# A change to a kernel

A Trainium2 kernel in raw Bass. Each change is traced through the code before it is run; then its result is given, and at the end why.

## The inputs

From the reference program:

~~~python
D_MODEL = 1024
BATCH = 1
SEQ = 512
DEPTH = 1
HEAD_DIM = 64
N_HEADS_NSA = 8
N_KV_NSA = 2
G_NSA = N_HEADS_NSA // N_KV_NSA
N_HEADS_SWA = 8
N_KV_SWA = 2
G_SWA = N_HEADS_SWA // N_KV_SWA
D_NSA = N_HEADS_NSA * HEAD_DIM
D_SWA = N_HEADS_SWA * HEAD_DIM
D_MIX = D_NSA + D_SWA
N_HEADS_TOTAL = N_HEADS_NSA + N_HEADS_SWA
KV_NSA = N_KV_NSA * HEAD_DIM
KV_SWA = N_KV_SWA * HEAD_DIM
N_NSA_BRANCHES = 3
IN_SPLITS = (D_NSA,) + (KV_NSA,) * (2 * N_NSA_BRANCHES) + (N_HEADS_NSA * N_NSA_BRANCHES, D_SWA, KV_SWA, KV_SWA)
N_IN = sum(IN_SPLITS)
CMP_LEN = 32
CMP_STRIDE = 16
CMP_HIDDEN = 256
SEL_LEN = 64
SEL_TOPK = 16
SEL_CHUNK = 64
NSA_WINDOW = 512
SWA_WINDOW = 128
BLOCK_Q = 128
N_EXPERTS = 16
N_GROUPS = 4
EXPERTS_PER_GROUP = N_EXPERTS // N_GROUPS
TOP_K = 2
D_EXPERT = 512
EPS = 1e-6
NEG_INF = -1e30
ATTN_SCALE = HEAD_DIM ** -0.5
kernel_name = 'hybrid_nsa_swa_sink_grouped_moe_adaln'
~~~

The reference program's inputs, by name, type and shape:

~~~text
x: float32 [1, 512, 1024]
c: float32 [1, 1024]
w_router: float32 [1024, 16]
ada_w: float32 [1, 1024, 6144]
ada_b: float32 [1, 6144]
norm1_g: float32 [1, 1024]
norm2_g: float32 [1, 1024]
w_in: float32 [1, 1024, 2072]
w_out: float32 [1, 1024, 1024]
nsa_q_gain: float32 [1, 64]
nsa_k_gain: float32 [1, 3, 64]
cmp_pos_k: float32 [1, 32, 64]
cmp_pos_v: float32 [1, 32, 64]
cmp_w1_k: float32 [1, 2048, 256]
cmp_w2_k: float32 [1, 256, 64]
cmp_w1_v: float32 [1, 2048, 256]
cmp_w2_v: float32 [1, 256, 64]
swa_q_gain: float32 [1, 64]
swa_k_gain: float32 [1, 64]
swa_sinks: float32 [1, 8]
beta_nsa: float32 [1, 512]
beta_swa: float32 [1, 512]
moe_w1: float32 [1, 16, 1024, 512]
moe_w3: float32 [1, 16, 1024, 512]
moe_w2: float32 [1, 16, 512, 1024]
~~~

## The kernel

This version passes the check below. Parts that the changes do not touch are left out, as marked.

~~~python
from contextlib import ExitStack
import concourse.bass as bass
from concourse import mybir
ALU = mybir.AluOpType
ACT = mybir.ActivationFunctionType
AX = mybir.AxisListType
F32 = mybir.dt.float32
BF16 = mybir.dt.bfloat16
I32 = mybir.dt.int32
U32 = mybir.dt.uint32
P = 128
T, D = 512, 1024
TT = T // P
KD = D // P
DH = 64
HN, HS, KV = 8, 8, 2
GQ = HN // KV
NK = 32
CMP_LEN, CMP_STRIDE, CMP_HID = 32, 16, 256
NC = (T - CMP_LEN) // CMP_STRIDE + 1
SWA_WINDOW = 128
NE, NG, EPG, DE = 16, 4, 4, 512
EPS = 1e-6
NEG = -1e30
ROUND = 2.0 ** 23
CHUNK = 4096
C_QN, C_KC, C_VC, C_KSL, C_VSL, C_KW, C_VW, C_GATE, C_QS, C_KS, C_VS = (
    0, 512, 640, 768, 896, 1024, 1152, 1280, 1304, 1816, 1944)
N_IN = 2072
KA = 5
W_GROUPS = [(0, 512), (512, 512), (1024, 280), (1304, 512), (1816, 256)]
R_QN, R_QS, R_KSL, R_KW, R_KS, N_R = 0, 8, 16, 18, 20, 22
NSA_UNITS = [[(3, 0, 0, 512, 0)], [(3, 1, 0, 512, 0)],
             [(0, 0, 0, 128, 0), (2, 0, 128, 384, 0)], [(0, 1, 0, 128, 0), (2, 1, 128, 384, 0)],
             [(1, 0, 0, 256, 0), (1, 1, 256, 256, 0)]]
SWA_UNITS = [[(0, 2, 0, 128, 0), (1, 2, 128, 256, 0)], [(2, 2, 0, 256, 128), (3, 2, 256, 256, 256)]]
NU, SU = len(NSA_UNITS), len(SWA_UNITS)
N_UNITS = GQ * (NU + SU)
SWA_SLOT = (0, 2, 3, 4)
BT = 32
NT = P // BT
HB, DN = DE // NT, D // NT
MIN_BLOCKS = 2
MAXB = (2 * T) // BT + MIN_BLOCKS * NE
N_ROWS = -(-(MAXB + 2) * BT // P) * P
def decoder_layer(nc, x, c, w_router, ada_w, ada_b, norm1_g, norm2_g, w_in, w_out, nsa_q_gain, nsa_k_gain,
# ... lines 47 to 51 left out
    with ctx:
        def sb(name, shape, dt=F32):
            return ctx.enter_context(nc.sbuf_tensor(name, shape, dt))
        def sem(name):
            return ctx.enter_context(nc.semaphore(name))
# ... lines 57 to 68 left out
        vrow = sb("vrow", [40, P])
        vcol = sb("vcol", [P, 40])
        gain_row = sb("gain_row", [6, P])
        gain_col = sb("gain_col", [P, 6])
        pos_row = sb("pos_row", [CMP_LEN // 2, 2 * P])
        pos_col = sb("pos_col", [P, CMP_LEN])
        sinks = sb("sinks", [P, HS])
        ident = sb("ident", [P, P])
# ... lines 77 to 88 left out
        def view(at, *shape):
            n = 1
            for d in shape:
                n *= d
            v = att[:, at[0]:at[0] + n]
            at[0] += n
            if len(shape) == 2:
                v = v.rearrange("p (a b) -> p a b", a=shape[0])
            if len(shape) == 3:
                v = v.rearrange("p (a b c) -> p a b c", a=shape[0], b=shape[1])
            return v
# ... lines 100 to 170 left out
        xs = nc.dram_tensor("expert_rows", (N_ROWS, D), F32, kind="Internal").ap()
        wr = sb("wr", [P, KD, NE])
        SLOT = (3, 0, 6)
        def chunk_of(slot, m, k):
            c = SLOT[slot] + m
            return pool_sb[:, c * CHUNK:(c + 1) * CHUNK].rearrange("p (k n) -> p k n", k=k)
        exp_w13 = [pool_sb[:, c * CHUNK:(c + 2) * CHUNK].rearrange("p (m k n) -> p m k n", m=2, k=KD) for c in SLOT]
        exp_w2 = [chunk_of(slot, 2, NT) for slot in range(3)]
        S2 = [ctx.enter_context(nc.psum_tensor(f"score{i}", [P, 2, 512], F32)) for i in range(2)]
        banks = [S2[0][:, 0, :], S2[0][:, 1, :], S2[1][:, 0, :], S2[1][:, 1, :]]
        banks += [ctx.enter_context(nc.psum_tensor(f"bank{i}", [P, 512], F32))[:, :] for i in range(4, 8)]
        s_small = sem("s_small")
        s_c = sem("s_c")
        s_ct = sem("s_ct")
        s_cc = sem("s_cc")
# ... lines 186 to 196 left out
        s_small_t = sem("s_small_t")
        s_cols = sem("s_cols")
        s_ada_used = sem("s_ada_used")
        s_mod = sem("s_mod")
        s_modc = sem("s_modc")
# ... lines 202 to 314 left out
        KSRC = [(C_KSL, R_KSL, 2), (C_KW, R_KW, 3), (C_KS, R_KS, 5)]
        V_COL = {0: C_VSL, 1: C_VW, 2: C_VS}
        def unit_of(u):
            if u < GQ * NU:
                return u // NU, u % NU, NSA_UNITS[u % NU]
            i, j = (u - GQ * NU) // SU, (u - GQ * NU) % SU
            return GQ + i, j, SWA_UNITS[j]
        def slope_of(t, b):
            return slopes_nsa[b * GQ + t] if t < GQ else slopes_swa[b * GQ + t - GQ]
        def slot_of(t):
            return t % 2 if t < GQ else SWA_SLOT[t - GQ]
        def width(segs):
            return segs[-1][2] + segs[-1][3]
        def sq_heads(at0, nh):
            return sqf[:, at0:at0 + TT * nh * DH].rearrange("p (i h d) -> p i h d", i=TT, h=nh)
        block = ctx.enter_context(nc.Block())
        N_ZERO = N_ROWS // P
        def blocks_of(eng, e):
            lo = eng.value_load(block_start[0:1, bass.ds(e, 1)], min_val=0, max_val=MAXB - MIN_BLOCKS)
            hi = eng.value_load(block_start[0:1, bass.ds(e + 1, 1)], min_val=MIN_BLOCKS, max_val=MAXB)
            return lo, hi
        def all_blocks(eng):
            return eng.value_load(block_start[0:1, NE:NE + 1], min_val=MIN_BLOCKS * NE, max_val=MAXB)
        def block_pairs(eng):
            return eng.value_load(block_start[0:1, NE + 1:NE + 2], min_val=MIN_BLOCKS * NE // 2, max_val=MAXB // 2)
        N_SMALL = 16 * (8 + 12)
        def ada1_slot(k, w):
            at = stage[:, k, 0:2 * w] if k < 3 else ring[:, 1, (k - 3) * 2 * KA * P:(k - 3) * 2 * KA * P + 2 * w]
            return at.rearrange("p (s n) -> p s n", s=2)
        def ada1_cols(part):
            return slice(0, KA * P) if part == 0 else slice(KA * P, D)
        X_BANK = (4, 5, 0, 1, 2, 6, 7, 6)
        def pj_bank(g, i):
            return banks[i] if g == 1 else banks[4 + i]
        @block.sync
        def _(sp):
            sp.dma_start(vrow[0:8, :], c.rearrange("a (r n) -> (a r) n", n=P)).then_inc(s_c, 16)
            for i in range(TT):
                sp.dma_start(x_sb[:, i, :], x_t[:, i, :]).then_inc(s_x[i], 16)
            def load_ada1(part, k):
                cols = ada1_cols(part)
                src = ada_t[k, :, 0:2 * D].rearrange("p (s n) -> p s n", s=2)[:, :, cols]
                sp.dma_start(ada1_slot(k, cols.stop - cols.start), src).then_inc(s_ada1[k], 16)
            for k in range(KD):
                load_ada1(0, k)
            for g, (c0, w) in enumerate(W_GROUPS[:2]):
                sp.dma_start(w_stage[:, g, 0:KA, 0:w], win_t[:, 0:KA, c0:c0 + w]).then_inc(s_wa[g], 16)
            for b in range(2):
                half = slice(b * GQ * DH, (b + 1) * GQ * DH)
                sp.dma_start(vrow[24:28, b * DH:(b + 1) * DH], beta_nsa[0, half].rearrange("(i d) -> i d", d=DH)).then_inc(s_small, 16)
                sp.dma_start(vrow[28:32, b * DH:(b + 1) * DH], beta_swa[0, half].rearrange("(i d) -> i d", d=DH)).then_inc(s_small, 16)
            for n, pos in enumerate((cmp_pos_k, cmp_pos_v)):
                sp.dma_start(pos_row[:, n * P:(n + 1) * P], pos[0].rearrange("(l b) d -> l (b d)", b=2)).then_inc(s_small, 16)
            for k in range(KD):
                sp.wait_ge(s_ada_used, k + 1)
# ... lines 370 to 373 left out
            def load_ada(n):
                g, k = n // KD, n % KD
                sp.wait_ge(s_ada_used, max(n + 6, KD + 3))
                sp.dma_start(stage[:, n % 3, :], ada_t[k, :, g * 2048:(g + 1) * 2048]).then_inc(s_ada_w[n % 3], 16)
# ... lines 378 to 380 left out
            for n, (w1, w2) in enumerate(((cmp_w1_k, cmp_w2_k), (cmp_w1_v, cmp_w2_v))):
                sp.dma_start(cmp_w1[:, n * CMP_LEN // 2:(n + 1) * CMP_LEN // 2, :], w1[0].rearrange("(l p) n -> p l n", p=P)).then_inc(s_cw, 16)
                sp.dma_start(cmp_w2[:, 2 * n:2 * n + 2, :], w2[0].rearrange("(b p) n -> p b n", p=P)).then_inc(s_cw, 16)
            sp.dma_start(wr[:], w_router.rearrange("(k p) n -> p k n", p=P)).then_inc(s_wr, 16)
# ... lines 385 to 393 left out
            MOE_W = (moe_w1, moe_w3, moe_w2)
            def load_matrix(e, m):
                done = e_w2[e % 3] if m == 2 else e_w13[e % 3]
                sp.dma_start(chunk_of(e % 3, m, DE // P if m == 2 else KD),
                             MOE_W[m][0, e].rearrange("(k p) n -> p k n", p=P)).then_inc(done, 16)
# ... lines 399 to 417 left out
                load_matrix(e + 3, 2)
            for i in range(TT):
                sp.wait_ge(o_fin, i + 1)
                sp.dma_start(out_t[:, i, :], x_sb[:, i, :]).then_inc(s_out, 16)
            sp.wait_ge(s_out, 16 * TT)
        @block.scalar
        def _(act):
            def step(ins):
                step.n += 1
                ins.then_inc(s_act, 1)
                act.wait_ge(s_act, step.n)
            step.n = 0
            act.dma_start(vrow[8:16, :], norm1_g.rearrange("a (r n) -> (a r) n", n=P)).then_inc(s_small, 16)
            act.dma_start(vrow[16:24, :], norm2_g.rearrange("a (r n) -> (a r) n", n=P)).then_inc(s_small, 16)
            act.wait_ge(s_acc0, 1)
            act.dma_start(acc[0:1, 0, :], ada_b[0:1, 0:2048]).then_inc(s_ada_b0, 16)
            gains = [nsa_q_gain[0:1], nsa_k_gain[0, 0:1], nsa_k_gain[0, 1:2], nsa_k_gain[0, 2:3], swa_q_gain[0:1], swa_k_gain[0:1]]
            for n, g in enumerate(gains):
                for b in range(2):
                    act.dma_start(gain_row[n:n + 1, b * DH:(b + 1) * DH], g).then_inc(s_small, 16)
            act.wait_ge(s_cc, 1)
            nc.scalar.activation(cond_e[:], vcol[:, 0:8], ACT.Exp, scale=-1.0).then_inc(s_ce, 1)
            for i in range(TT):
                act.wait_ge(s_x[i], 16)
                nc.scalar.activation(norm_x[:, i, :], x_sb[:, i, :], ACT.Square, accum_out=ssq[:, i:i + 1]).then_inc(s_ssq, 1)
# ... lines 443 to 448 left out
            def modulated(k, src):
                nc.scalar.activation(featT[:, k, :], src, ACT.Identity, scale=mod_col[:, k:k + 1],
                                     bias=mod_col[:, 8 + k:9 + k]).then_inc(s_u_a, 1)
            act.wait_ge(s_modc, 1)
            for k in range(1, KA, 2):
                act.wait_ge(s_tr, 3 + k)
                modulated(k, banks[X_BANK[k]])
            act.wait_ge(s_modc, 2)
            act.wait_ge(s_raw, 2)
            modulated(KA + 1, featT[:, KA + 1, :])
# ... lines 459 to 461 left out
                    nc.scalar.activation(proj[:, i, c0:c0 + n], pj_bank(g, i)[:, 0:n], ACT.Copy).then_inc(s_pje_a, 1)
                act.wait_ge(s_pje_v, 2 * (g + 1))
                act.wait_ge(s_pje_a, 2 * (g + 1))
                at0, c1, w1 = [(0, C_QN, 512), (0, C_KSL, 128), (512, C_KW, 128), (2048, C_QS, 512), (1024, C_KS, 128)][g]
                if g == 1:
                    act.wait_ge(s_hred, 1)
                nc.scalar.activation(sqf[:, at0:at0 + TT * w1].rearrange("p (i n) -> p i n", i=TT), proj[:, :, c1:c1 + w1],
                                     ACT.Square).then_inc(s_sq, 1)
                if g + 3 < len(W_GROUPS):
                    act.wait_ge(s_pj, (g + 1) * TT)
                    c1, n1 = W_GROUPS[g + 3]
                    act.dma_start(w_stage[:, g % 3, :, 0:n1], win_t[:, :, c1:c1 + n1]).then_inc(s_win[g % 3], 16)
            nc.scalar.activation(gates[:], proj[:, :, C_GATE:C_GATE + 3 * HN], ACT.Exp, scale=-1.0).then_inc(s_gexp, 1)
            for n in range(4):
                act.wait_ge(s_zt, n + 1)
                nc.scalar.activation(zT[0:DH, n, :], banks[2 + n][0:DH, :], ACT.Copy)
                nc.scalar.activation(zT[DH:P, n, 0:T - 1], banks[2 + n][DH:P, 1:T], ACT.Copy).then_inc(s_zT, 1)
            for n in range(3):
                act.wait_ge(s_kt, n + 1)
                nc.scalar.activation(kT[:, n, :], banks[n % 2], ACT.Copy,
                                     scale=gain_col[:, KSRC[n][2]:KSRC[n][2] + 1]).then_inc(s_kT, 1)
            act.wait_ge(s_hid, 1)
            for n in range(2):
                nc.scalar.activation(hid[0:KV * NC, n * CMP_HID:(n + 1) * CMP_HID], banks[4 + n][0:KV * NC, 0:CMP_HID],
                                     ACT.Gelu_apprx_tanh).then_inc(s_gelu, 1)
# ... lines 487 to 494 left out
            for b in range(2):
                half = slice(b * DH, (b + 1) * DH)
                m = nc.scalar.activation(kcBD[half, b * NK:b * NK + NC], banks[6][half, 0:NC], ACT.Copy, scale=gain_col[half, 1:2])
            m.then_inc(s_kcT, 1)
            def queries_T(t):
                act.wait_ge(a_qt, t + 1)
                gain = 0 if t < GQ else 4
                Y = banks[6 + (t if t < GQ else GQ) % 2]
                nc.scalar.activation(qT[:, slot_of(t), :], Y, ACT.Copy, scale=gain_col[:, gain:gain + 1]).then_inc(a_qT, 1)
            def out_T(t):
                last = NU * (t + 1) if t < GQ else GQ * NU + SU * (t - GQ + 1)
                act.wait_ge(a_pv, last)
                O = banks[6 + t % 2]
                nc.scalar.activation(squares[:, t, :], O, ACT.Square)
                nc.scalar.activation(featT[:, t, :], O, ACT.Copy, scale=vcol[:, 24 + t:25 + t]).then_inc(n_o if t < GQ else w_o, 1)
            def exps(u):
                t, j, segs = unit_of(u)
                act.wait_ge(a_m, u + 1)
                for b in range(2):
                    for n, (q, r, off, w, k0) in enumerate(segs):
                        p = probs[:, u % 3, b, off:off + w]
                        m = nc.scalar.activation(p, p, ACT.Exp, scale=-1.0, bias=nmax[:, u % 3, b, n:n + 1],
                                                 accum_out=sums[:, u % 3, b, n:n + 1])
                if t >= GQ:
                    m = nc.scalar.activation(esink[:, u % 3], esink[:, u % 3], ACT.Exp)
                m.then_inc(a_p, 1)
            def evac(u):
                t, j, segs = unit_of(u)
                act.wait_ge(a_t, u + 1)
                if u >= 2:
                    act.wait_ge(a_pv, u - 1)
                nc.scalar.activation(probsT[:, u % 2, 0, 0:width(segs)], banks[4][:, 0:width(segs)], ACT.Copy).then_inc(a_ev_a, 1)
            def cmp_exp(t):
                act.wait_ge(c_m, t + 1)
                for b in range(2):
                    m = nc.scalar.activation(scm[:, :, b, :], scm[:, :, b, :], ACT.Exp, scale=slope_of(t, b))
                m.then_inc(c_e, 1)
            def cmp_T(t):
                act.wait_ge(c_t, t + 1)
                nc.scalar.activation(pcT[0:2 * NK, :], banks[6 + t % 2][0:2 * NK, :], ACT.Copy).then_inc(c_T, 1)
# ... lines 535 to 539 left out
            for u in range(N_UNITS):
                t, j, segs = unit_of(u)
                evac(u)
                if t < GQ - 1 and j == 1:
                    queries_T(t + 1)
                if t == GQ - 1 and j >= 1:
                    queries_T(GQ + j - 1)
                if j == 0 and t > 0:
                    out_T(t - 1)
                    if t < GQ:
                        cmp_T(t)
                if u + 2 < N_UNITS:
                    exps(u + 2)
                if t < GQ - 1 and j == 3:
                    cmp_exp(t + 1)
            out_T(2 * GQ - 1)
            act.wait_ge(o_rs, 1)
            def scaled(j):
                act.wait_ge(o_pj, j + 1)
                if j >= 2:
                    act.wait_ge(o_x, j - 1)
                nc.scalar.activation(o_tmp[:, j % 2, :], banks[2 * (j % 2)], ACT.Copy, scale=orstd[:, j // 2:j // 2 + 1]).then_inc(o_a, 1)
            def squares2(i):
                act.wait_ge(o_x, 2 * i + 2)
                nc.scalar.activation(junk2, x_sb[:, i, :], ACT.Square, accum_out=ssq2[:, i:i + 1]).then_inc(r_sq, 1)
                act.wait_ge(r_sq, i + 1)
            def u2_out(i):
                act.wait_ge(r_tr, i + 1)
                for k in range(4):
                    m = nc.scalar.activation(featT[:, 4 + k, i * P:(i + 1) * P], banks[5 + 2 * (i % 2)][:, k * P:(k + 1) * P],
                                             ACT.Identity, scale=mod_col[:, 20 + k:21 + k], bias=mod_col[:, 28 + k:29 + k])
                m.then_inc(r_ev_a, 1)
            for j in range(2 * TT):
                scaled(j)
                if j % 2 == 1 and j >= 3:
                    squares2((j - 3) // 2)
                if j % 2 == 1 and j >= 5:
                    u2_out((j - 5) // 2)
            squares2(3)
# ... lines 579 to 582 left out
            def xg_load(g):
                act.dma_start(xg, xs[bass.ds(g * BT, BT), :]).then_inc(s_xg, 16)
            def xg_T(g):
                for k in range(3):
                    m = nc.scalar.activation(xgT[:, 5 + k, :], banks[5][:, k * BT:(k + 1) * BT], ACT.Identity,
                                             scale=mod_col[:, 21 + k:22 + k], bias=mod_col[:, 29 + k:30 + k])
                m.then_inc(m_xa, 1)
            def block_of_rows(g):
                act.wait_ge(m_h1, g + 1)
                nc.scalar.activation(silu, banks[0][:, 0:HB], ACT.Silu).then_inc(m_si, 1)
                act.wait_ge(m_xt, g + 2)
                xg_load(g + 2)
                xg_T(g + 1)
                act.wait_ge(m_ht, g + 1)
                nc.scalar.activation(hT, banks[6][:, 0:P], ACT.Copy).then_inc(m_hT, 1)
# ... lines 598 to 609 left out
        def _(pool):
            nc.gpsimd.memset(ident[:], 0.0).then_inc(s_gp, 1)
            nc.gpsimd.memset(acc[:, 0, :], 0.0).then_inc(s_acc0, 1)
            nc.gpsimd.memset(acc[:, 1, :], 0.0).then_inc(s_acc0, 1)
            nc.gpsimd.memset(ones[:], 1.0).then_inc(s_gp, 1)
            nc.gpsimd.memset(minus_half[:], -0.5).then_inc(s_gp, 1)
            pool.wait_ge(s_gp, 3)
            nc.gpsimd.affine_select(out=ident[:], in_=ident[:], compare_op=ALU.not_equal, fill=1.0, base=0,
                                    pattern=[[-1, P]], channel_multiplier=1).then_inc(s_const, 1)
            nc.gpsimd.memset(rowok[:], 1.0)
            nc.gpsimd.memset(zeros_b[:], 0.0)
            nc.gpsimd.iota(strip, pattern=[[1, 512]], base=-384, channel_multiplier=-1, allow_small_or_imprecise_dtypes=True)
            nc.gpsimd.iota(strip_w, pattern=[[1, 256]], base=-128, channel_multiplier=-1, allow_small_or_imprecise_dtypes=True)
            nc.gpsimd.iota(strip_c, pattern=[[-P, TT], [CMP_STRIDE, NK]], base=CMP_LEN - 1, channel_multiplier=-1,
                           allow_small_or_imprecise_dtypes=True).then_inc(s_poolc, 1)
            pool.wait_ge(s_poolc, 1)
            nc.gpsimd.affine_select(out=strip, in_=strip, compare_op=ALU.is_ge, fill=NEG, base=384,
                                    pattern=[[-1, 512]], channel_multiplier=1)
            nc.gpsimd.affine_select(out=strip_w, in_=strip_w, compare_op=ALU.is_ge, fill=NEG, base=P,
                                    pattern=[[-1, 256]], channel_multiplier=1)
            nc.gpsimd.affine_select(out=strip_c, in_=strip_c, compare_op=ALU.is_ge, fill=NEG, base=1 - CMP_LEN,
                                    pattern=[[P, TT], [-CMP_STRIDE, NK]], channel_multiplier=1)
            nc.gpsimd.affine_select(out=rowok[:], in_=rowok[:], compare_op=ALU.is_ge, fill=0.0, base=1 - CMP_LEN,
                                    pattern=[[P, TT]], channel_multiplier=1).then_inc(s_poolc, 1)
            pool.wait_ge(s_poolc, 2)
# ... lines 635 to 679 left out
            def store_rows(y, g, n):
                pool.wait_ge(m_ye, g + 2)
                pool.dma_start(xs[bass.ds(g * BT, BT), :].rearrange("r (h n) -> h r n", h=NT), y).then_inc(s_ys[n], 16)
# ... lines 683 to 691 left out
                for b in range(2):
                    pool.indirect_dma_start(out=yab[:, b, i, :], out_offset=None, in_=xs,
                                            in_offset=bass.IndirectOffsetOnAxis(ap=idx[:, b * TT + i:b * TT + i + 1], axis=0)
                                            ).then_inc(c_g[i], 16)
        @block.vector
        def _(dve):
            def step(ins):
                step.n += 1
                ins.then_inc(s_dve, 1)
                dve.wait_ge(s_dve, step.n)
            step.n = 0
            dve.wait_ge(s_ct, 1)
            nc.vector.tensor_copy(vcol[:, 0:8], banks[7][:, 0:8]).then_inc(s_cc, 1)
            dve.wait_ge(s_ce, 1)
            step(nc.vector.tensor_scalar(cond_e[:], cond_e[:], 1.0, None, ALU.add))
            step(nc.vector.reciprocal(cond_e[:], cond_e[:]))
            dve.wait_ge(s_cc, 1)
            step(nc.vector.tensor_tensor(cond[:], cond_e[:], vcol[:, 0:8], ALU.mult))
            dve.wait_ge(s_small_t, 1)
            nc.vector.tensor_copy(vcol[:, 8:32], banks[0][:, 8:32])
            nc.vector.tensor_copy(gain_col[:], banks[1][:, 0:6])
            nc.vector.tensor_copy(pos_col[:], banks[2][:, 0:CMP_LEN]).then_inc(s_cols, 1)
            dve.wait_ge(s_ssq, TT)
            nc.vector.tensor_scalar(rstd[:], ssq[:], 1.0 / D, EPS, ALU.mult, ALU.add).then_inc(s_ms, 1)
            dve.wait_ge(s_rs, 1)
            for i in range(TT):
                nc.vector.tensor_scalar(norm_x[:, i, :], x_sb[:, i, :], rstd[:, i:i + 1], None, ALU.mult).then_inc(s_nx, 1)
            def ada1(part, k):
                dve.wait_ge(s_ada1[k], 16 * (part + 1))
                if part == 0 and k == 0:
                    dve.wait_ge(s_ada_b0, 16)
                if part + k > 0:
                    dve.wait_ge(s_ada_used, KD * part + k)
                cols = ada1_cols(part)
                a = acc[:, 0, :].rearrange("p (s n) -> p s n", s=2)[:, :, cols]
                nc.vector.scalar_tensor_tensor(out=a, in0=ada1_slot(k, cols.stop - cols.start), scalar=cond[:, k:k + 1],
                                               in1=a, op0=ALU.mult, op1=ALU.add).then_inc(s_ada_used, 1)
            def mod1_columns(k0, k1):
                n = k1 - k0
                nc.vector.scalar_tensor_tensor(out=mod_col[:, k0:k1], in0=banks[3][:, 2 * k0 + n:2 * k1], scalar=1.0, in1=vcol[:, 8 + k0:8 + k1],
                                               op0=ALU.add, op1=ALU.mult)
                nc.vector.tensor_copy(mod_col[:, 8 + k0:8 + k1], banks[3][:, 2 * k0:2 * k0 + n]).then_inc(s_modc, 1)
            for k in range(KD):
                ada1(0, k)
            dve.wait_ge(s_mod, 1)
            mod1_columns(0, KA)
            dve.wait_ge(s_modc, 1)
            for k in range(0, KA, 2):
                dve.wait_ge(s_tr, 3 + k)
                nc.vector.tensor_scalar(featT[:, k, :], banks[X_BANK[k]], mod_col[:, k:k + 1], mod_col[:, 8 + k:9 + k],
                                        ALU.mult, ALU.add).then_inc(s_u_v, 1)
            for k in range(KD):
                ada1(1, k)
            dve.wait_ge(s_mod, 2)
            mod1_columns(KA, KD)
            dve.wait_ge(s_modc, 2)
            dve.wait_ge(s_raw, KD - KA)
            for k in range(KA, KD, 2):
                nc.vector.tensor_scalar(featT[:, k, :], featT[:, k, :], mod_col[:, k:k + 1], mod_col[:, 8 + k:9 + k],
                                        ALU.mult, ALU.add).then_inc(s_u_v, 1)
            def ada(n):
                g, k = n // KD, n % KD
                dve.wait_ge(s_ada_w[n % 3], 16 * ((n - KD - (n - 2) % 3) // 3 + 1))
                if k == 0:
                    if g < 2:
                        dve.wait_ge(s_ada_b, 16)
                    else:
                        dve.wait_ge(s_ada_b2, 16)
                dve.wait_ge(s_ada_used, n + KD)
                nc.vector.scalar_tensor_tensor(out=acc[:, g % 2, :], in0=stage[:, n % 3, :], scalar=cond[:, k:k + 1],
                                               in1=acc[:, g % 2, :], op0=ALU.mult, op1=ALU.add).then_inc(s_ada_used, 1)
            n = KD
            for g, (c0, w) in enumerate(W_GROUPS):
                for i in range(0, TT, 2):
                    dve.wait_ge(s_pj, g * TT + i + 1)
                    nc.vector.tensor_copy(proj[:, i, c0:c0 + w], pj_bank(g, i)[:, 0:w]).then_inc(s_pje_v, 1)
                    if i == 0 and g > 0:
                        dve.wait_ge(s_sq, g)
                        at0, r0, nh = [(0, R_QN, 8), (0, R_KSL, 2), (512, R_KW, 2), (2048, R_QS, 8)][g - 1]
                        nc.vector.tensor_reduce(hstat[:, :, r0:r0 + nh], sq_heads(at0, nh), AX.X, ALU.add).then_inc(s_hred, 1)
                    for _ in range(2):
                        if n < 3 * KD:
                            ada(n)
                            n += 1
                            if n == 2 * KD:
                                dve.wait_ge(s_mod, 3)
                                nc.vector.tensor_copy(gate1_row[:, 0:512], banks[0][:])
                                nc.vector.tensor_copy(gate1_row[:, 512:1024], banks[1][:])
                                nc.vector.tensor_copy(mod_col[:, 24:32], banks[2][:, 0:8]).then_inc(s_modc, 1)
                            if n == 3 * KD:
                                dve.wait_ge(s_mod, 4)
# ... lines 783 to 786 left out
                                nc.vector.scalar_tensor_tensor(
                                    out=mod_col[:, 16:24], in0=banks[2][:, 0:8], scalar=1.0, in1=vcol[:, 16:24],
                                    op0=ALU.add, op1=ALU.mult).then_inc(s_modc, 1)
            dve.wait_ge(s_sq, 5)
            nc.vector.tensor_reduce(hstat[:, :, R_KS:R_KS + 2], sq_heads(1024, 2), AX.X, ALU.add).then_inc(s_hred, 1)
# ... lines 792 to 804 left out
            for n in range(4):
                s2, v = n // KV, n % KV
                for half in range(2):
# ... lines 808 to 810 left out
                    ins = nc.vector.tensor_tensor(blk[:, l0:l0 + CMP_STRIDE // 2, v * NC:(v + 1) * NC], win,
                                                  pos_col[:, l0:l0 + CMP_STRIDE // 2].unsqueeze(2).broadcast_to([P, CMP_STRIDE // 2, NC]),
                                                  ALU.add)
            ins.then_inc(s_blk, 1)
# ... lines 815 to 828 left out
            def chain(ins, sem, base):
                chain.n += 1
                ins.then_inc(sem, 1)
                dve.wait_ge(sem, base + chain.n)
            chain.n = 0
            def ac(ins):
                chain(ins, a_chain, 0)
# ... lines 836 to 841 left out
            def queries(t):
                c0, r0 = (C_QN, R_QN) if t < GQ else (C_QS, R_QS)
                g = t % GQ
                if t >= 2:
                    dve.wait_ge(a_qt, t - 1)
                q = proj[:, :, c0:c0 + HN * DH].rearrange("p i (b g d) -> p i b g d", b=2, g=GQ)[:, :, :, g, :]
                rs = hrstd[:, :, r0:r0 + HN].rearrange("p i (b g) -> p i b g", b=2)[:, :, :, g]
                nc.vector.tensor_tensor(qhat[t % 2].rearrange("p i (b d) -> p i b d", b=2), q,
                                        rs.unsqueeze(3).broadcast_to([P, TT, 2, DH]), ALU.mult).then_inc(a_q, 1)
# ... lines 851 to 891 left out
            def evac(u):
                t, j, segs = unit_of(u)
                dve.wait_ge(a_t, u + 1)
                if u >= 2:
                    dve.wait_ge(a_pv, u - 1)
                nc.vector.tensor_copy(probsT[:, u % 2, 1, 0:width(segs)], banks[5][:, 0:width(segs)]).then_inc(a_ev_v, 1)
            def cmp_masked(t):
                dve.wait_ge(c_s, t + 1)
                if t > 0:
                    dve.wait_ge(c_t, t)
                Y = banks[6 + t % 2][:, 0:TT * 2 * NK].rearrange("p (i b n) -> p i b n", i=TT, b=2)
                ac(nc.vector.tensor_tensor(scm, Y, strip_c.unsqueeze(2).broadcast_to([P, TT, 2, NK]), ALU.add))
                ac(nc.vector.tensor_reduce(cmax[:], scm, AX.X, ALU.max, negate=True))
                nc.vector.tensor_tensor(scm, scm, cmax[:].unsqueeze(3).broadcast_to([P, TT, 2, NK]), ALU.add).then_inc(c_m, 1)
            def cmp_weights(t):
                dve.wait_ge(c_e, t + 1)
                ac(nc.vector.tensor_reduce(cfac[:], scm, AX.X, ALU.add))
                ac(nc.vector.reciprocal(cfac[:], cfac[:]))
                g = gates[:].rearrange("p i (b g c) -> p i b g c", b=2, g=GQ)[:, :, :, t, 0]
                ac(nc.vector.tensor_tensor(cfac[:], cfac[:], g, ALU.mult))
                nc.vector.tensor_tensor(scm, scm, cfac[:].unsqueeze(3).broadcast_to([P, TT, 2, NK]), ALU.mult).then_inc(c_w, 1)
            def add_squares(n):
                if n < GQ:
                    dve.wait_ge(n_o, n + 1)
                else:
                    dve.wait_ge(w_o, n - GQ + 1)
                first = n // GQ * GQ
                add_squares.n += 1
                nc.vector.tensor_tensor(squares[:, first, :], squares[:, first, :], squares[:, n, :], ALU.add).then_inc(o_sq, 1)
                dve.wait_ge(o_sq, add_squares.n)
# ... lines 922 to 928 left out
            for u in range(N_UNITS):
# ... lines 930 to 945 left out
                if t == GQ and j == 1:
                    add_squares(GQ - 1)
                if t > GQ + 1 and j == 1:
                    add_squares(t - 1)
            add_squares(2 * GQ - 1)
# ... lines 951 to 954 left out
            def residual1(j):
                i, h = j // 2, slice((j % 2) * 512, (j % 2 + 1) * 512)
                dve.wait_ge(o_a, j + 1)
                t = o_tmp[:, j % 2, :]
                chain(nc.vector.scalar_tensor_tensor(out=t, in0=banks[2 * (j % 2) + 1], scalar=orstd[:, TT + i:TT + i + 1], in1=t,
                                                     op0=ALU.mult, op1=ALU.add), r_chain, 0)
                chain(nc.vector.tensor_tensor(t, t, gate1_row[:, h], ALU.mult), r_chain, 0)
                nc.vector.tensor_tensor(x_sb[:, i, h], x_sb[:, i, h], t, ALU.add).then_inc(o_x, 1)
            def norm2(i):
                dve.wait_ge(r_sq, i + 1)
                nc.vector.tensor_scalar(rstd2[:, i:i + 1], ssq2[:, i:i + 1], 1.0 / D, EPS, ALU.mult, ALU.add).then_inc(r_ms, 1)
                dve.wait_ge(r_rs, i + 1)
                dve.wait_ge(o_x, 2 * i + 2)
                nc.vector.tensor_scalar(norm_x[:, i, :], x_sb[:, i, :], rstd2[:, i:i + 1], None, ALU.mult).then_inc(r_xh, 1)
            def u2_out(i):
                dve.wait_ge(r_tr, i + 1)
                for k in range(4):
                    m = nc.vector.tensor_scalar(featT[:, k, i * P:(i + 1) * P], banks[4 + 2 * (i % 2)][:, k * P:(k + 1) * P],
                                                mod_col[:, 16 + k:17 + k], mod_col[:, 24 + k:25 + k], ALU.mult, ALU.add)
                m.then_inc(r_ev_v, 1)
            for j in range(2 * TT):
                residual1(j)
                if j % 2 == 1 and j >= 3:
                    norm2((j - 3) // 2)
                if j % 2 == 1 and j >= 5:
                    u2_out((j - 5) // 2)
            norm2(3)
            u2_out(2)
            u2_out(3)
            def ch(ins):
                chain(ins, r_chain, 0)
            def g4(v):
                return v.rearrange("p i (g e) -> p (i g) e", e=EPG)
            def flat(v):
                return v.rearrange("p i g -> p (i g)")
            def over(v, n):
                return v.unsqueeze(2).broadcast_to([P, v.shape[1], n])
# ... lines 992 to 1000 left out
            def first_max(onehot, scores, best, work, count):
                ch(nc.vector.tensor_reduce(best, scores, AX.X, ALU.max))
                ch(nc.vector.tensor_tensor(work, scores, over(best, EPG), ALU.is_equal))
                ch(nc.vector.tensor_tensor(work, work, descend.unsqueeze(1).broadcast_to([P, count, EPG]), ALU.mult))
                ch(nc.vector.tensor_reduce(flat(cmax4)[:, 0:count], work, AX.X, ALU.max))
                ch(nc.vector.tensor_tensor(onehot, work, over(flat(cmax4)[:, 0:count], EPG), ALU.is_equal))
# ... lines 1007 to 1042 left out
            def xg_T(g):
                dve.wait_ge(m_xt, g + 1)
                for k in range(5):
                    m = nc.vector.tensor_scalar(xgT[:, k, :], banks[4][:, k * BT:(k + 1) * BT], mod_col[:, 16 + k:17 + k],
                                                mod_col[:, 24 + k:25 + k], ALU.mult, ALU.add)
                m.then_inc(m_xv, 1)
            def rows_out(y, upto):
                dve.wait_ge(m_y, upto)
                nc.vector.tensor_tensor(y, banks[2][:, 0:DN], gate2_part[:], ALU.mult).then_inc(m_ye, 1)
            def block_of_rows(g):
                dve.wait_ge(m_si, g + 1)
                nc.vector.tensor_tensor(hmid, silu, banks[0][:, HB:2 * HB], ALU.mult).then_inc(m_h, 1)
                xg_T(g + 1)
# ... lines 1056 to 1071 left out
            last = dve.value_load(block_start[0:1, NE + 2:NE + 3], min_val=MIN_BLOCKS * NE - 1, max_val=MAXB)
            rows_out(y_last[0], last)
            rows_out(y_last[1], last + 1)
            for i in range(TT):
                dve.wait_ge(c_g[i], 32)
                ch(nc.vector.scalar_tensor_tensor(out=x_sb[:, i, :], in0=yab[:, 0, i, :], scalar=wab[:, i:i + 1], in1=x_sb[:, i, :],
                                                  op0=ALU.mult, op1=ALU.add))
                nc.vector.scalar_tensor_tensor(out=x_sb[:, i, :], in0=yab[:, 1, i, :], scalar=wab[:, TT + i:TT + i + 1],
                                               in1=x_sb[:, i, :], op0=ALU.mult, op1=ALU.add).then_inc(o_fin, 1)
        @block.tensor
        def _(pe):
            pe.wait_ge(s_const, 1)
            pe.wait_ge(s_c, 16)
            nc.tensor.transpose(banks[7][:, 0:8], vrow[0:8, :], ident[0:8, 0:8]).then_inc(s_ct, 1)
            pe.wait_ge(s_small, N_SMALL)
            nc.tensor.transpose(banks[0][:, 0:32], vrow[0:32, :], ident[0:32, 0:32])
            nc.tensor.transpose(banks[1][:, 0:6], gain_row[:, :], ident[0:6, 0:6])
            for n in range(2):
                h = CMP_LEN // 2
                m = nc.tensor.transpose(banks[2][:, n * h:(n + 1) * h], pos_row[:, n * P:(n + 1) * P], ident[0:h, 0:h])
            m.then_inc(s_small_t, 1)
            pe.wait_ge(s_cols, 1)
            pe.wait_ge(s_cc, 1)
            def x_transposes(k):
                if k == KD - 1:
                    pe.wait_ge(s_raw, 1)
                pe.wait_ge(s_nx, TT)
                for i in range(TT):
                    m = nc.tensor.transpose(banks[X_BANK[k]][:, i * P:(i + 1) * P], norm_x[:, i, k * P:(k + 1) * P], ident[:])
                m.then_inc(s_tr, 1)
            for k in (KA, KA + 1, *range(KA), KD - 1):
                x_transposes(k)
            def mod1(k0, k1):
                n = k1 - k0
                for j in range(2 * n):
                    at0 = (j // n) * D + (k0 + j % n) * P
                    m = nc.tensor.matmul(banks[3][:, 2 * k0 + j:2 * k0 + j + 1], acc[:, 0, at0:at0 + P], ones[:, 0:1], start=True, stop=True)
                m.then_inc(s_mod, 1)
            def project(g, i, k0, k1):
                c0, n = W_GROUPS[g]
                for k in range(k0, k1):
                    if g == 0 and i == 0 and k < KA:
                        pe.wait_ge(s_u_a if k % 2 else s_u_v, k // 2 + 1)
                    m = nc.tensor.matmul(pj_bank(g, i)[:, 0:n], featT[:, k, i * P:(i + 1) * P], w_stage[:, g % 3, k, 0:n],
                                         start=(k == 0), stop=(k == KD - 1))
                return m
            pe.wait_ge(s_ada_used, KD)
            mod1(0, KA)
            for g in range(2):
                pe.wait_ge(s_wa[g], 16)
                for i in range(TT - g):
                    if g == 0 and i == 2:
                        pe.wait_ge(s_raw, KD - KA)
                    project(g, i, 0, KA)
            pe.wait_ge(s_ada_used, 2 * KD)
            mod1(KA, KD)
            pe.wait_ge(s_u_v, 5)
            pe.wait_ge(s_u_a, 3)
            for g in range(2):
                pe.wait_ge(s_win[g], 16)
                for i in range(TT):
                    project(g, i, 0 if g == 1 and i == TT - 1 else KA, KD).then_inc(s_pj, 1)
            for g in range(2, len(W_GROUPS)):
                pe.wait_ge(s_win[g % 3], 16 * (g // 3 + 1))
                for i in range(TT):
                    pe.wait_ge(s_pje_v if i % 2 == 0 else s_pje_a, 2 * (0 if g == 2 else g - 1) + i // 2 + 1)
                    project(g, i, 0, KD).then_inc(s_pj, 1)
                if g in (2, 4):
                    b = 1 if g == 2 else 0
                    pe.wait_ge(s_ada_used, 24 if g == 2 else 32)
                    if g == 2:
                        pe.wait_ge(s_pje_v, 4)
                        pe.wait_ge(s_pje_a, 4)
                    if g == 4:
                        pe.wait_ge(s_modc, 3)
                    row, col = (0, 1024) if g == 2 else (1024, 0)
                    for h in range(2):
# ... lines 1149 to 1152 left out
                    m.then_inc(s_mod, 1)
            pe.wait_ge(s_modc, 4)
            pe.wait_ge(s_pje_v, 10)
            pe.wait_ge(s_pje_a, 10)
            for n in range(4):
                for i in range(TT):
                    z = proj[:, i, C_KC + n * DH:C_KC + (n + 1) * DH]
                    nc.tensor.matmul(banks[2 + n][0:DH, i * P:(i + 1) * P], z, ident[:], start=True, stop=True)
                    m = nc.tensor.matmul(banks[2 + n][DH:P, i * P:(i + 1) * P], z, ident[:], start=True, stop=True)
                m.then_inc(s_zt, 1)
            for n in range(3):
# ... lines 1164 to 1166 left out
                for i in range(TT):
                    m = nc.tensor.transpose(banks[n % 2][:, i * P:(i + 1) * P], khat[:, n, i, :], ident[:])
                m.then_inc(s_kt, 1)
            pe.wait_ge(s_blk, 1)
            pe.wait_ge(s_cw, 64)
            for s2 in range(2):
                for l in range(CMP_LEN // 2):
                    m = nc.tensor.matmul(banks[4 + s2][0:KV * NC, 0:CMP_HID], blk[:, s2 * CMP_LEN // 2 + l, :],
                                         cmp_w1[:, s2 * CMP_LEN // 2 + l, :], start=(l == 0), stop=(l == CMP_LEN // 2 - 1))
            m.then_inc(s_hid, 1)
            pe.wait_ge(s_gelu, 2)
            for n in range(4):
                m = nc.tensor.transpose(banks[6][:, n * KV * NC:(n + 1) * KV * NC], hid[0:KV * NC, n * P:(n + 1) * P],
                                        ident[0:KV * NC, 0:KV * NC])
            m.then_inc(s_hidt, 1)
            pe.wait_ge(s_hidT, 1)
# ... lines 1183 to 1190 left out
            pe.wait_ge(s_kchat, 1)
            nc.tensor.transpose(banks[6][:, 0:NC], kchat[0:NC, :], ident[0:NC, 0:NC]).then_inc(s_kct, 1)
            pe.wait_ge(s_kcT, 1)
            def queries_T(t):
                pe.wait_ge(a_q, t + 1)
                Y = banks[6 + (t if t < GQ else GQ) % 2]
                if t > GQ:
                    pe.wait_ge(a_qT, t)
                if GQ >= t >= 2:
                    pe.wait_ge(n_o, t - 1)
                for i in range(TT):
                    m = nc.tensor.transpose(Y[:, i * P:(i + 1) * P], qhat[t % 2][:, i, :], ident[:])
                m.then_inc(a_qt, 1)
            def scores(u):
                t, j, segs = unit_of(u)
                if j == 0:
                    pe.wait_ge(a_qT, t + 1)
                if u >= 2:
                    pe.wait_ge(a_m, u - 1)
                for q, r, off, w, k0 in segs:
                    for b in range(2):
                        half = slice(b * DH, (b + 1) * DH)
                        m = nc.tensor.matmul(banks[2 * (u % 2) + b][:, off:off + w], qT[half, slot_of(t), q * P:(q + 1) * P],
                                             kT[half, r, k0:k0 + w], start=True, stop=True)
                m.then_inc(a_s, 1)
            def weighed_T(u):
                t, j, segs = unit_of(u)
                pe.wait_ge(a_d, u + 1)
                if u >= 1:
                    pe.wait_ge(a_ev_a, u)
                    pe.wait_ge(a_ev_v, u)
                for q, r, off, w, k0 in segs:
                    for at0 in range(off, off + w, P):
                        for b in range(2):
                            m = nc.tensor.transpose(banks[4 + b][:, at0:at0 + P], probs[:, u % 3, b, at0:at0 + P], ident[:])
                m.then_inc(a_t, 1)
            def values(u):
                t, j, segs = unit_of(u)
                O = banks[6 + t % 2]
# ... lines 1230 to 1251 left out
            def cmp_scores(t):
                pe.wait_ge(a_qT, t + 1)
                for i in range(TT):
                    m = nc.tensor.matmul(banks[6 + t % 2][:, i * 2 * NK:(i + 1) * 2 * NK], qT[:, slot_of(t), i * P:(i + 1) * P], kcBD,
                                         start=True, stop=True)
                m.then_inc(c_s, 1)
            def cmp_T(t):
                pe.wait_ge(c_w, t + 1)
                for i in range(TT):
                    m = nc.tensor.matmul(banks[6 + t % 2][0:2 * NK, i * P:(i + 1) * P], scm[:, i, :, :].rearrange("p b n -> p (b n)"),
                                         ident[:], start=True, stop=True)
                m.then_inc(c_t, 1)
            queries_T(0)
# ... lines 1265 to 1289 left out
            def half_project(j, g):
                i, h = j // 2, slice((j % 2) * 512, (j % 2 + 1) * 512)
                for k in range(4):
                    m = nc.tensor.matmul(banks[2 * (j % 2) + g], featT[:, 4 * g + k, i * P:(i + 1) * P], w_out_sb[:, 4 * g + k, h],
                                         start=(k == 0), stop=(k == 3))
                return m
            def out_project(j):
                pe.wait_ge(o_x, j - 1)
                half_project(j, 0)
                half_project(j, 1).then_inc(o_pj, 1)
# ... lines 1300 to 1311 left out
            def x_hat_T(i):
                pe.wait_ge(r_xh, i + 1)
                if i == 1:
                    pe.wait_ge(o_ms, 1)
                if i >= 2:
                    pe.wait_ge(r_ev_a, i - 1)
                    pe.wait_ge(r_ev_v, i - 1)
                for k in range(KD):
                    m = nc.tensor.transpose(banks[4 + 2 * (i % 2) + k // 4][:, (k % 4) * P:(k % 4 + 1) * P], norm_x[:, i, k * P:(k + 1) * P],
                                            ident[:])
                m.then_inc(r_tr, 1)
            def logits(i):
                pe.wait_ge(r_ev_a, i + 1)
                pe.wait_ge(r_ev_v, i + 1)
                for k in range(KD):
                    m = nc.tensor.matmul(banks[0][:, i * NE:(i + 1) * NE], featT[:, k, i * P:(i + 1) * P], wr[:, k, :],
                                         start=(k == 0), stop=(k == KD - 1))
                m.then_inc(r_lg, 1)
# ... lines 1330 to 1349 left out
            def xg_T():
                for k in range(KD):
                    at0 = (k % 5) * BT
                    m = nc.tensor.transpose(banks[4 + k // 5][:, at0:at0 + BT], xg[:, k * P:(k + 1) * P], ident[0:BT, 0:BT])
                m.then_inc(m_xt, 1)
            def inner(slot, g):
                pe.wait_ge(m_xa, g + 1)
                pe.wait_ge(m_xv, g + 1)
                for k in range(KD):
                    if k == KD - 1:
                        pe.wait_ge(s_xg, g * 16 + 32)
                    for h in range(NT):
                        mm = nc.tensor.matmul(banks[0][h * BT:(h + 1) * BT, 0:2 * HB], xgT[:, k, :], exp_w13[slot][:, :, k, h * HB:(h + 1) * HB],
                                              start=(k == 0), stop=(k == KD - 1))
                mm.then_inc(m_h1, 1)
            def outer(g, slot):
                pe.wait_ge(m_hT, g + 1)
                pe.wait_ge(m_ye, g + 1)
                for c in range(NT):
                    for h in range(NT):
                        mm = nc.tensor.matmul(banks[2][h * BT:(h + 1) * BT, 0:DN], hT[:, c * BT:(c + 1) * BT],
                                              exp_w2[slot][:, c, h * DN:(h + 1) * DN], start=(c == 0), stop=(c == NT - 1))
                mm.then_inc(m_y, 1)
            def inner_T(g):
                pe.wait_ge(m_h, g + 1)
                nc.tensor.transpose(banks[6][:, 0:P], hmid, ident[:]).then_inc(m_ht, 1)
            def stage_of(g, slot, slot_before, uses):
                pe.wait_ge(e_w13[slot], uses * 32)
                inner(slot, g)
                xg_T()
                pe.wait_ge(e_w2[slot], uses * 16)
                outer(g - 1, slot_before)
                inner_T(g)
            def expert(e, slot, uses):
                lo, hi = blocks_of(pe, e)
                stage_of(lo, slot, (slot + 2) % 3, uses)
                with pe.Fori(lo + 1, hi) as g:
                    stage_of(g, slot, slot, uses)
# ... lines 1388 to 1400 left out
_INS = ['x', 'c', 'w_router', 'ada_w', 'ada_b', 'norm1_g', 'norm2_g', 'w_in', 'w_out', 'nsa_q_gain', 'nsa_k_gain',
        'cmp_pos_k', 'cmp_pos_v', 'cmp_w1_k', 'cmp_w2_k', 'cmp_w1_v', 'cmp_w2_v', 'swa_q_gain', 'swa_k_gain',
        'swa_sinks', 'beta_nsa', 'beta_swa', 'moe_w1', 'moe_w3', 'moe_w2']
def kernel(**inputs):
# ... lines 1405 to 1410 left out
    for name in _INS:
        a = _np.ascontiguousarray(inputs[name])
        arrays[f"in_{name}"] = a
        args.append(nc.dram_tensor(f"in_{name}", a.shape, _mybir.dt.from_np(a.dtype), kind="ExternalInput").ap())
    args.append(nc.dram_tensor("out_dram", (1, T, D), F32, kind="ExternalOutput").ap())
# ... lines 1416 to 1419 left out
~~~

## The check

Each version is built for the chip and then run in the instruction-level simulator with its race detector on. The run must end, and the outputs must be finite and agree with the reference within bounds. A version can fail by a data race, a semaphore race, a deadlock, NaN or inf, wrong values, a read of memory that it has not written, or a refusal by the build. The simulator fills memory that was never written with NaN and refuses most reads of bytes that still belong to an earlier tile.

## Change 1, to the kernel above

~~~diff
--- before.py
+++ after.py
@@ -337,7 +337,7 @@
             return eng.value_load(block_start[0:1, NE:NE + 1], min_val=MIN_BLOCKS * NE, max_val=MAXB)
         def block_pairs(eng):
             return eng.value_load(block_start[0:1, NE + 1:NE + 2], min_val=MIN_BLOCKS * NE // 2, max_val=MAXB // 2)
-        N_SMALL = 16 * (8 + 12)
+        N_SMALL = 16 * (7 + 12)
         def ada1_slot(k, w):
             at = stage[:, k, 0:2 * w] if k < 3 else ring[:, 1, (k - 3) * 2 * KA * P:(k - 3) * 2 * KA * P + 2 * w]
             return at.rearrange("p (s n) -> p s n", s=2)
@@ -349,6 +349,7 @@
         @block.sync
         def _(sp):
             sp.dma_start(vrow[0:8, :], c.rearrange("a (r n) -> (a r) n", n=P)).then_inc(s_c, 16)
+            sp.dma_start(vrow[8:16, :], norm1_g.rearrange("a (r n) -> (a r) n", n=P)).then_inc(s_c, 16)
             for i in range(TT):
                 sp.dma_start(x_sb[:, i, :], x_t[:, i, :]).then_inc(s_x[i], 16)
             def load_ada1(part, k):
@@ -427,7 +428,6 @@
                 ins.then_inc(s_act, 1)
                 act.wait_ge(s_act, step.n)
             step.n = 0
-            act.dma_start(vrow[8:16, :], norm1_g.rearrange("a (r n) -> (a r) n", n=P)).then_inc(s_small, 16)
             act.dma_start(vrow[16:24, :], norm2_g.rearrange("a (r n) -> (a r) n", n=P)).then_inc(s_small, 16)
             act.wait_ge(s_acc0, 1)
             act.dma_start(acc[0:1, 0, :], ada_b[0:1, 0:2048]).then_inc(s_ada_b0, 16)
@@ -471,6 +471,7 @@
                     act.wait_ge(s_pj, (g + 1) * TT)
                     c1, n1 = W_GROUPS[g + 3]
                     act.dma_start(w_stage[:, g % 3, :, 0:n1], win_t[:, :, c1:c1 + n1]).then_inc(s_win[g % 3], 16)
+            act.wait_ge(s_cols, 1)
             nc.scalar.activation(gates[:], proj[:, :, C_GATE:C_GATE + 3 * HN], ACT.Exp, scale=-1.0).then_inc(s_gexp, 1)
             for n in range(4):
                 act.wait_ge(s_zt, n + 1)
@@ -701,16 +702,12 @@
                 dve.wait_ge(s_dve, step.n)
             step.n = 0
             dve.wait_ge(s_ct, 1)
-            nc.vector.tensor_copy(vcol[:, 0:8], banks[7][:, 0:8]).then_inc(s_cc, 1)
+            nc.vector.tensor_copy(vcol[:, 0:16], banks[7][:, 0:16]).then_inc(s_cc, 1)
             dve.wait_ge(s_ce, 1)
             step(nc.vector.tensor_scalar(cond_e[:], cond_e[:], 1.0, None, ALU.add))
             step(nc.vector.reciprocal(cond_e[:], cond_e[:]))
             dve.wait_ge(s_cc, 1)
             step(nc.vector.tensor_tensor(cond[:], cond_e[:], vcol[:, 0:8], ALU.mult))
-            dve.wait_ge(s_small_t, 1)
-            nc.vector.tensor_copy(vcol[:, 8:32], banks[0][:, 8:32])
-            nc.vector.tensor_copy(gain_col[:], banks[1][:, 0:6])
-            nc.vector.tensor_copy(pos_col[:], banks[2][:, 0:CMP_LEN]).then_inc(s_cols, 1)
             dve.wait_ge(s_ssq, TT)
             nc.vector.tensor_scalar(rstd[:], ssq[:], 1.0 / D, EPS, ALU.mult, ALU.add).then_inc(s_ms, 1)
             dve.wait_ge(s_rs, 1)
@@ -749,6 +746,10 @@
             for k in range(KA, KD, 2):
                 nc.vector.tensor_scalar(featT[:, k, :], featT[:, k, :], mod_col[:, k:k + 1], mod_col[:, 8 + k:9 + k],
                                         ALU.mult, ALU.add).then_inc(s_u_v, 1)
+            dve.wait_ge(s_small_t, 1)
+            nc.vector.tensor_copy(vcol[:, 16:32], banks[3][:, 48:64])
+            nc.vector.tensor_copy(gain_col[:], banks[3][:, 64:70])
+            nc.vector.tensor_copy(pos_col[:], banks[3][:, 96:96 + CMP_LEN]).then_inc(s_cols, 1)
             def ada(n):
                 g, k = n // KD, n % KD
                 dve.wait_ge(s_ada_w[n % 3], 16 * ((n - KD - (n - 2) % 3) // 3 + 1))
@@ -1081,16 +1082,8 @@
         @block.tensor
         def _(pe):
             pe.wait_ge(s_const, 1)
-            pe.wait_ge(s_c, 16)
-            nc.tensor.transpose(banks[7][:, 0:8], vrow[0:8, :], ident[0:8, 0:8]).then_inc(s_ct, 1)
-            pe.wait_ge(s_small, N_SMALL)
-            nc.tensor.transpose(banks[0][:, 0:32], vrow[0:32, :], ident[0:32, 0:32])
-            nc.tensor.transpose(banks[1][:, 0:6], gain_row[:, :], ident[0:6, 0:6])
-            for n in range(2):
-                h = CMP_LEN // 2
-                m = nc.tensor.transpose(banks[2][:, n * h:(n + 1) * h], pos_row[:, n * P:(n + 1) * P], ident[0:h, 0:h])
-            m.then_inc(s_small_t, 1)
-            pe.wait_ge(s_cols, 1)
+            pe.wait_ge(s_c, 32)
+            nc.tensor.transpose(banks[7][:, 0:16], vrow[0:16, :], ident[0:16, 0:16]).then_inc(s_ct, 1)
             pe.wait_ge(s_cc, 1)
             def x_transposes(k):
                 if k == KD - 1:
@@ -1123,6 +1116,13 @@
                     if g == 0 and i == 2:
                         pe.wait_ge(s_raw, KD - KA)
                     project(g, i, 0, KA)
+            pe.wait_ge(s_small, N_SMALL)
+            nc.tensor.transpose(banks[3][:, 32:64], vrow[0:32, :], ident[0:32, 0:32])
+            nc.tensor.transpose(banks[3][:, 64:70], gain_row[:, :], ident[0:6, 0:6])
+            for n in range(2):
+                h = CMP_LEN // 2
+                m = nc.tensor.transpose(banks[3][:, 96 + n * h:96 + (n + 1) * h], pos_row[:, n * P:(n + 1) * P], ident[0:h, 0:h])
+            m.then_inc(s_small_t, 1)
             pe.wait_ge(s_ada_used, 2 * KD)
             mod1(KA, KD)
             pe.wait_ge(s_u_v, 5)
@@ -1130,6 +1130,9 @@
             for g in range(2):
                 pe.wait_ge(s_win[g], 16)
                 for i in range(TT):
+                    if g == 1 and i == TT - 1:
+                        pe.wait_ge(s_cols, 1)
+                        pe.wait_ge(s_modc, 2)
                     project(g, i, 0 if g == 1 and i == TT - 1 else KA, KD).then_inc(s_pj, 1)
             for g in range(2, len(W_GROUPS)):
                 pe.wait_ge(s_win[g % 3], 16 * (g // 3 + 1))
~~~

### Trace

1. Hunks in order.
 - `N_SMALL` goes from 16*20 to 16*19.
 - SP gains a DMA of `norm1_g` into `vrow[8:16]`, counted on `s_c`.
 - ACT loses that DMA, which counted on `s_small`.
 - ACT gains `act.wait_ge(s_cols, 1)` before the `gates` Exp.
 - DVE's first copy widens to `vcol[:, 0:16]` from bank 7. The three copies behind `s_small_t` are removed there.
 - Those copies reappear before `ada`, reading bank 3 columns 48:64, 64:70 and 96:128.
 - PE waits `s_c` 32 and transposes 16 rows into bank 7. The small transposes and the wait on `s_cols` go.
 - The small transposes return after the partial projections, into bank 3.
 - Before `project(1, 3, ...)` PE waits `s_cols` 1 and `s_modc` 2.

2. Does 19 match the increments on `s_small`? SP issues 2 loops of 2 beta DMAs (4) and 2 position DMAs, making 6. ACT issues `norm2_g` and 6*2 gains, making 13. The total is 19, or 304. The old count was 20 with `norm1_g`, so the constant is right in both versions. The wait asks for the full sum, so no partial DMA completion can meet it.

3. `s_c`: two DMAs of 16 now feed it, and the only printed waiter asks for 32. The Trainium skill's DMA page warns that DMAs sharing a semaphore can mix their partial counts; 32 is the full sum of both, so both have landed. The rows are 0:8 and 8:16, the latter from a 1024-long vector viewed as 8x128. The transpose has input [16,128], identity 16x16 and output [128,16], which is legal.

4. Bank 7 is then overwritten by `x_transposes(6)`, since `X_BANK[6]` is 7. Is the copy done? `x_transposes(5)` goes to bank 6 first, and `pe.wait_ge(s_cc, 1)` still stands before both. `s_cc` is incremented by the copy that reads 0:16. Ordered.

5. Removed waits: PE no longer passes `s_small` and `s_cols` before the x transposes. The old `s_cols` wait protected banks 0, 1 and 2, where small results lay. Those banks are now first written by `x_transposes(2)`, (3) and (4), with no earlier user printed. DVE's removed `s_small_t` wait protected only the moved copies.

6. `mod1_columns(0, 5)` reads `vcol[:, 8:13]` (norm1). Who writes it? The first copy does, from bank 7 columns 8:13, which hold vrow rows 8 to 12. DVE itself waits `s_cc` 1 before `cond`, so this same-engine read-after-write is waited on. The later call reads `vcol[:, 13:16]`, also written by that copy. Columns 16:24 are first read in the `n == 3 * KD` part, after `s_mod` 4.

7. Is that read of 16:24 ordered with the moved copy on the same engine? DVE waits `s_mod` 4, which PE raises only long after its wait on `s_cols` before `project(1, 3)`. `s_cols` comes from the `pos_col` copy, the last of three on a strict FIFO engine. The same chain covers `pos_col` in `blk`, since `s_mod` 3 and 4 precede that code.

8. PE's new bank 3 transposes against DVE's read of bank 3 in `mod1_columns(0, 5)`: a collision? Before them PE runs `project(0, 0, 0, 5)`, whose k=0 waits `s_u_v` 1. DVE increments `s_u_v` only after `dve.wait_ge(s_modc, 1)`, and `s_modc` comes from the second instruction of `mod1_columns`. So DVE has finished with bank 3.
 The printed ACT lines read bank 3 first in the g=1 evacuation of i=3, much later; ACT's lines 443 to 448 and 459 to 461 are left out.

9. Layout in bank 3: `mod1(0,5)` uses columns 0 to 9, and `mod1(5,8)` has n=3 and uses 10 to 15. `vrow` fills 32:64, so row 16 is column 48, and `[48:64]` gives rows 16 to 31 for `vcol[16:32]`. Gains take 64:70. Positions take 96:112 and 112:128. Nothing overlaps, and all lie below 512. Rows 0:16 of `vrow` are covered by `s_c`, 16:32 by `s_small`.

10. `mod1(5, 8)` comes after the transposes with `start=True`. Does that destroy columns 48 to 127? The PSUM page of the Trainium skill says that such a matmul clears bits over the bank, not data, so VectorE still reads the old bytes. No later matmul accumulates on those columns. `project(1, 3, 0, 8)` starts at k=0 with a start, overwriting. Harmless.

11. DVE's reads against PE's later writes to bank 3. DVE reaches the small copies after `s_mod` 2, hence after `mod1(5,8)` completed. In between PE runs projections into banks 4 to 7 and 0 to 2. The next write to bank 3 is `project(1, 3, ...)`, behind `s_cols` 1 and `s_modc` 2. The first covers all three small copies; the second covers `mod1_columns(5, 8)`. No simultaneous access remains on the printed lines.

12. Can it hang? PE's `s_small` wait needs SP DMAs that precede SP's first `s_ada_used` wait, and ACT DMAs needing only `s_acc0` from Pool. DVE's `s_small_t` wait needs PE's transposes, which PE issues before waiting `s_ada_used` 16. DVE reaches 16 on its own through `ada1(1, k)`; the loads for that are in the partly left-out SP lines. PE's `s_cols` wait needs DVE past `s_mod` 2, `s_raw` 3 and `s_small_t`, all produced earlier on PE or ACT. `s_win` waits precede as before. No cycle.

13. ACT's added `s_cols` wait stands after the five projection evacuations, and `s_cols` already precedes the last g=1 projection. It cannot block. The first printed ACT reads of `gain_col` (`kT`) and `vcol[:, 24 + t]` follow it. Earlier printed ACT code reads only `vcol[:, 0:8]`, ready at `s_cc`, and `mod_col`.

14. Legality: the DVE copies are fp32 with one PSUM input, and the transposes start at partition 0. SP's extra DMA is ordinary.

15. Weighing: no fault was found in counts, layout, order or waits. The riskiest access is DVE's read of bank 3 beside PE's projections; `pe.wait_ge(s_cols, 1)` with `pe.wait_ge(s_modc, 2)` before `project(1, 3)` closes it, and on the other side the `s_u_v` wait at k=0. The remaining doubt is a left-out line that reads one of the moved columns early. The forecast is that the version passes.

Verdict before the run: it passes the check (chance of passing: 88 in 100).

### Result

The version passed the check.

## Why change 1 passed

A near version failed with a data race:

~~~text
PsumBankConflict: PSUM bank conflict (core 0): DVE READ(score1) and the earlier PE WRITE(score1) both use PSUM bank 3, partitions 0-31, and nothing orders them: the earlier instruction is PE instruction #88 and engine DVE is only synchronized with PE instructions through #82.
Prior Instruction I-2289 :  PE Matmult out=[dt.float32@score1_set+527:[[1024, 128], [1, 1]]] in=[dt.float32@ones_set:[[128, 128], [1, 1]], dt.float32@pool_sb_set+30592:[[38912, 128], [1, 128]]] start_tensor_calc=True stop_tensor_calc=True tile_size=(128, 128) tile_position=(0, 0)  update:S[s_mod]++1
[cut]
~~~

From that version to this one:

~~~diff
--- before.py
+++ after.py
@@ -740,8 +740,4 @@
             for k in range(KD):
                 ada1(1, k)
-            dve.wait_ge(s_small_t, 1)
-            nc.vector.tensor_copy(vcol[:, 16:32], banks[3][:, 48:64])
-            nc.vector.tensor_copy(gain_col[:], banks[3][:, 64:70])
-            nc.vector.tensor_copy(pos_col[:], banks[3][:, 96:96 + CMP_LEN]).then_inc(s_cols, 1)
             dve.wait_ge(s_mod, 2)
             mod1_columns(KA, KD)
@@ -751,4 +747,8 @@
                 nc.vector.tensor_scalar(featT[:, k, :], featT[:, k, :], mod_col[:, k:k + 1], mod_col[:, 8 + k:9 + k],
                                         ALU.mult, ALU.add).then_inc(s_u_v, 1)
+            dve.wait_ge(s_small_t, 1)
+            nc.vector.tensor_copy(vcol[:, 16:32], banks[3][:, 48:64])
+            nc.vector.tensor_copy(gain_col[:], banks[3][:, 64:70])
+            nc.vector.tensor_copy(pos_col[:], banks[3][:, 96:96 + CMP_LEN]).then_inc(s_cols, 1)
             def ada(n):
                 g, k = n // KD, n % KD
~~~

The riskiest place is PSUM bank 3, which after the change holds the modulation columns and also the small transposes that DVE copies out. PE issues those transposes, then waits `s_ada_used` 16 and runs `mod1(KA, KD)`, six matmuls into columns 10 to 15 of the same bank. DVE's wait on `s_small_t` says nothing about them.

In this version the copies follow `dve.wait_ge(s_mod, 2)`, and the last of those matmuls carries `m.then_inc(s_mod, 1)`, so DVE reads after they complete. The next write to bank 3, `project(1, 3, ...)`, waits for `s_cols` 1 and `s_modc` 2.

The near version had the copies before `dve.wait_ge(s_mod, 2)`. Its message fits: the PE write at `score1_set+527` is column 15 of the second bank of `score1`, that is bank 3, and it updates `s_mod`. DVE was synchronized through #82, and #88 is six instructions later, the six matmuls; #82 is then likely the last transpose. Which of the copies was the DVE read is not named in the lines shown.

The PSUM page of the Trainium skill gives the rule: two engines on one bank and quadrant collide even at different columns, so waiting for the bytes read is not enough.

On a chip. No chip run of this version is shown, and a pass in the simulator leaves that open.

The trace in hindsight. The forecast was right. Step 11 decided it: "DVE reaches the small copies after `s_mod` 2, hence after `mod1(5,8)` completed", which is exactly the order that the near version lacked. Step 8 closes the earlier side through `s_u_v`, and step 9's column 15 agrees with the message. The count of 19, or 304, holds: 6 from SP and 13 from ACT. Step 8 (ACT's lines), step 12 (the part 1 loads and `s_raw`) and step 15 rested partly on left-out lines; the pass settles the doubt of an early read there, for the simulator only.

To carry over. When results are moved into a PSUM bank that another matmul group also writes, check that the reading engine waits for every PE write to that bank issued before PE next waits for that read itself (here `s_ada_used` 16 is a wait on DVE, but not on the copies), not only for the writes of the columns it reads.
